# A change to a kernel

A Trainium2 kernel in raw Bass. Each change is traced through the code before it is run; then its result is given, and at the end why.

## The inputs

From the reference program:

~~~python
D_MODEL = 1024
BATCH = 1
SEQ = 512
DEPTH = 2
CHUNK = 64
HEAD_DIM = 64
ROT_DIM = HEAD_DIM // 4
ROPE_THETA = 500000.0
N_HEADS_A = 6
N_HEADS_B = 5
N_HEADS_C = 5
WIDTH_A = N_HEADS_A * HEAD_DIM
WIDTH_B = N_HEADS_B * HEAD_DIM
WIDTH_C = N_HEADS_C * HEAD_DIM
MIX_WIDTH = WIDTH_A + WIDTH_B + WIDTH_C
IDX_HEADS = 8
IDX_DIM = 64
TOPK_MAX = 256
PREV_CHUNKS = 8
BAND = (PREV_CHUNKS + 1) * CHUNK
REL_CLIP = 128
Q_BLOCK = 128
N_BRANCH = 3
FFN_HIDDEN = -(-8 * D_MODEL // (3 * 256)) * 256
RMS_EPS = 1e-6
FORGET_BIAS_LO = 2.0
FORGET_BIAS_HI = 6.0
SPLIT_SIZES = (WIDTH_A, WIDTH_A, WIDTH_A, IDX_HEADS * IDX_DIM, IDX_DIM, IDX_HEADS,
               3 * WIDTH_B, 3 * WIDTH_C, N_HEADS_C, N_BRANCH * D_MODEL)
IN_WIDTH = sum(SPLIT_SIZES)
CTX_LEN = 256
GRID_W = 64
POOL_WIDTH = 512
POOL_WINDOWS = (2, 4, 8, 16)
POOL_GROUPS = len(POOL_WINDOWS)
POOL_GC = POOL_WIDTH // POOL_GROUPS
N_HEADS = 4
V_DIM = 2 * HEAD_DIM
QK_WIDTH = N_HEADS * 2 * HEAD_DIM
ROPE_BASE = 10000.0
def setup_inputs(seed=0):
    out = dict(first_inputs(seed))
    for name, value in second_inputs(seed + 1).items():
        if name != "x":
            out[name + "_2"] = value
    return out
def setup_inputs(seed=0):
    import zlib
    import numpy as np
    out = dict(_drawn_inputs(seed))
    spreads = {}
    factors = {'ada_b': 3.679,
     'norm1_g': 4.099,
     'rel_bias': 3.373,
     'g_mix_2': 7.047,
     'g_mlp_2': 3.836,
     'lam_q2_2': 5.216,
     'g_subln_2': 8.0}
    for name, (base, spread) in spreads.items():
        noise = np.random.default_rng([zlib.crc32(name.encode()), seed]).standard_normal(out[name].shape)
        drawn = base * np.exp(spread * noise) if base else spread * noise
        out[name] = __import__('jax').numpy.asarray(drawn.astype(out[name].dtype))
    for name, factor in factors.items():
        out[name] = (out[name] * factor).astype(out[name].dtype)
    return out
~~~

## The kernel

This version passes the check below. Parts that the changes do not touch are left out, as marked.

~~~python
from contextlib import ExitStack, contextmanager
import numpy as np
import concourse.bass as bass
from concourse import mybir
from concourse.alu_op_type import AluOpType as ALU
F32 = mybir.dt.float32
F32R = mybir.dt.float32r
BF16 = mybir.dt.bfloat16
I32 = mybir.dt.int32
ACT = mybir.ActivationFunctionType
AX = mybir.AxisListType
P = 128
D = 1024
KT = D // P
T = 512
TT = T // P
TC = 256
TA = TC + T
HD = 64
CHUNK = 64
EPS = 1e-6
NEG = -1.0e30
TAKEN = -3.0e38
TOPK = min(256, T // 4)
HA, HB, HC, HI = 6, 5, 5, 8
WA, WB, WC = HA * HD, HB * HD, HC * HD
OQA, OKA, OVA = 0, WA, 2 * WA
OQI = 3 * WA
OKI = OQI + HI * HD
OWI = OKI + HD
OB = OWI + HI
OC = OB + 3 * WB
OF = OC + 3 * WC
OG = OF + HC
INW = OG + 3 * D
FFN = -(-8 * D // 768) * 256
TILES = ([OQA + P * i for i in range(6)] + [OQI + P * i for i in range(4)] + [OKI]
         + [o + P * i for o in (OB, OB + WB, OC, OC + WC) for i in range(3)] + [OF])
TA0, TQI, TKI, TB0, TC0, TF = 0, 6, 10, 11, 17, 23
REL = 128
NH2 = 4
POOLW = 512
WINDOWS = (2, 4, 8, 16)
INW2 = 2048
DFF = 4 * D
DEPTH = 2
PAD = 8
UPAD = TA + 4 * PAD
REL_ROW = 512
SLOT = 9 * 2 * P
CREDIT = 4096
class Progress:
    def __init__(self, nc, sem, engine=None, step=1):
        self.sem, self.step, self.steps = sem, step, 0
        self.count = CREDIT
        (engine or nc.sync).sem_inc(sem, self.count)
    def after(self, instruction):
        instruction.then_inc(self.sem, self.step)
        self.builder.waiting.pop(id(self.engine), None)
        self.count = self.count + self.step
        self.steps += self.step
        return (self, self.count, self.steps)
class Buffer:
    def __init__(self, writer):
        self.writer, self.last = writer, []
class Builder:
    def __init__(self, nc, plan):
        self.nc, self.plan, self.n_loops = nc, plan, 0
        self.ctx = ExitStack()
        self.marks = []
        self.counters, self.seen, self.waiting = [], {}, {}
        self.pe = self.counter("pe_done", nc.tensor)
        self.act = self.counter("act_done", nc.scalar)
        self.dve = self.counter("dve_done", nc.vector)
        self.pool = self.counter("pool_done", nc.gpsimd)
        self.held = self.ctx.enter_context(nc.semaphore("held"))
    def counter(self, name, engine=None, step=1):
        c = Progress(self.nc, self.ctx.enter_context(self.nc.semaphore(name)), engine, step)
        c.engine, c.builder = engine, self
        self.counters.append(c)
        return c
    def wait(self, engine, *tokens):
        for token in tokens:
            if token is None:
                continue
            if isinstance(token, list):
                self.wait(engine, *token)
                continue
            counter, count, steps = token
            key = (id(engine), id(counter))
            if steps is not None and self.seen.get(key, -1) >= steps:
                continue
            waiting = self.waiting.setdefault(id(engine), set())
            if not isinstance(count, int) and id(counter) in waiting:
                self.hold(engine)
                waiting.clear()
            engine.wait_ge(counter.sem, count)
            waiting.add(id(counter))
            if not isinstance(count, int) and engine not in (self.nc.tensor, self.nc.scalar):
                self.hold(engine)
                waiting.clear()
            if steps is not None:
                self.seen[key] = steps
    def mark(self, name):
        self.marks.append((name, self.nc.next_id()))
    def hold(self, engine):
        engine.sem_inc(self.held, 1)
    def acquire(self, buffer):
        self.wait(buffer.writer, *buffer.last)
    @contextmanager
    def loop(self, trips, buffers, engines=None):
        key = self.n_loops
        self.n_loops += 1
        plan = self.plan.get(key, {})
        for b in buffers:
            self.acquire(b)
        if engines is None:
            self.hold(self.nc.tensor)
        start = [(c, c.count, c.steps) for c in self.counters]
        at = {id(c): n for n, (c, _, _) in enumerate(start)}
        before = [b.last for b in buffers]
        seen = dict(self.seen)
        delta = plan.get("delta", [0] * len(start))
        ends = plan.get("ends", [None] * len(buffers))
        kw = {} if engines is None else {"engines": engines}
        with self.nc.Fori(0, trips, **kw) as i:
            self.seen = {}
            for (c, count, _), d in zip(start, delta):
                if d:
                    c.count = count + i * d
            carried = []
            for b, end in zip(buffers, ends):
                if end is not None:
                    b.last = [(start[n][0], start[n][1] + i * delta[n] + (off - delta[n]), None)
                              for n, off in end]
                else:
                    b.last = list(b.last)
                carried.append(b.last)
            yield i
            found = [c.steps - s for c, _, s in start]
            now = []
            for b, was in zip(buffers, carried):
                now.append(None if b.last is was else
                           [(at[id(c)], steps - start[at[id(c)]][2]) for c, _, steps in b.last])
            self.plan[key] = {"delta": found, "ends": now}
        for (c, count, steps), d in zip(start, found):
            c.count = count + trips * d
            c.steps = steps + trips * d
        for b, end, was in zip(buffers, now, before):
            b.last = was if end is None else [
                (start[n][0], start[n][1] + (trips - 1) * found[n] + off,
                 start[n][2] + (trips - 1) * found[n] + off) for n, off in end]
        self.seen = seen
def dyn(ap, index):
    if isinstance(index, int):
        return ap[:, index]
    got = ap[:, bass.ds(index, 1)]
    if len(got.shape) == 3:
        return got.rearrange("p a n -> p (a n)")
    return got
def program(nc, plan, a, n_first=2, n_second=2):
# ... lines 162 to 165 left out
    def sb(scope, name, shape, dt=F32):
        names[name] = names.get(name, 0) + 1
        if names[name] > 1:
            name = f"{name}_{names[name]}"
        return scope.enter_context(nc.sbuf_tensor(name, shape, dt))
    top = b.ctx
    X = sb(top, "x", [P, KT, TA])
    raw = sb(top, "raw_weights", [P, 2, SLOT])
# ... lines 174 to 184 left out
    psum = top.enter_context(nc.psum_tensor("psum", [P, 8 * 512], F32))
    bank = [psum[:, 512 * n:512 * n + 512] for n in range(8)]
    bank_use = [Buffer(tensor) for _ in range(8)]
    arrived = [b.counter(f"weights_arrived{r}", step=16) for r in range(2)]
    loaded = [b.counter(f"small_load{n}", step=16) for n in range(8)]
    loads = [0]
    raw_use = [Buffer(sync), Buffer(sync)]
    split_use = [Buffer(gpsimd), Buffer(gpsimd)]
    ring = [0]
    def load(dst, src):
        loads[0] += 1
        return loaded[loads[0] % 8].after(sync.dma_start(dst, src))
    def fetch(kt, cols, pieces):
        r = ring[0] % 2
        ring[0] += 1
        view = raw[:, r, 0:kt * cols].rearrange("p (k n) -> p k n", k=kt)
        b.acquire(raw_use[r])
        for ks, cs, rows, src in pieces:
            token = arrived[r].after(sync.dma_start(view[0:rows, ks, cs], src))
        return r, view, token
    def weights(kt, cols, pieces):
        r, _, token = fetch(kt, cols, pieces)
# ... lines 207 to 217 left out
    def rows_of(w, l, r0, kt, c0, cols):
        if l is None:
            v = w[r0:r0 + kt * P] if isinstance(r0, int) else w[bass.ds(r0, kt * P)]
        else:
            v = w[bass.ds(l, 1)].rearrange("l r c -> (l r) c") if not isinstance(l, int) else w[l]
            v = v[r0:r0 + kt * P] if isinstance(r0, int) else v[bass.ds(r0, kt * P)]
        v = v.rearrange("(k p) c -> p k c", p=P)
        return v[:, :, c0:c0 + cols] if isinstance(c0, int) else v[:, :, bass.ds(c0, cols)]
    def matrix(w, l, c0, cols, kt=KT, r0=0):
        return weights(kt, cols, [(slice(0, kt), slice(0, cols), P, rows_of(w, l, r0, kt, c0, cols))])
    def product(out, stationary, moving, first, last):
        (sh, sl), (mh, ml) = stationary, moving
        tensor.matmul(out, sh, mh, start=first, stop=False)
        tensor.matmul(out, sh, ml, start=False, stop=False)
        return tensor.matmul(out, sl, mh, start=False, stop=last)
# ... lines 233 to 249 left out
    START = t_init
    def all_done(*engines):
        for e in engines:
            for c in (pe, act, dve):
                if c.steps:
                    b.wait(e, (c, c.count, c.steps))
    def condition(sources):
        with ExitStack() as s:
            cin = sb(s, "cond_in", [P, 2, KT])
            sg = sb(s, "cond_sigmoid", [P, 2, KT])
            all_done(sync, vector)
            t = [load(cin[:, m, :], src) for m, src in enumerate(sources)]
            z = dve.after(vector.memset(cond[:], 0.0))
            m = len(sources)
            b.wait(scalar, t)
            t = act.after(scalar.activation(sg[:, 0:m, :], cin[:, 0:m, :], ACT.Sigmoid))
            b.wait(vector, t, z)
            for n in range(m):
                dve.after(vector.tensor_tensor(cond[:, :, n], cin[:, n, :], sg[:, n, :], ALU.mult))
            all_done(sync)
    def ada(w, bias, l, m):
        with ExitStack() as s:
            rows = sb(s, "ada_rows", [P, 2, 512])
            bcol = sb(s, "ada_bias", [P, 48])
            row_use = Buffer(scalar)
            all_done(sync, scalar, vector, tensor)
            t_b = load(bcol[:], bias)
            b.wait(vector, t_b)
            with b.loop(6, [*raw_use, *bank_use[0:4], row_use]) as i:
                for half in range(2):
                    b.acquire(bank_use[half])
                    for q in range(2):
                        c0 = i * 1024 + (half * 2 + q) * 256
                        r, view, t = fetch(KT, 256, [(slice(0, KT), slice(0, 256), P,
                                                      rows_of(w, l, 0, KT, c0, 256))])
                        b.wait(tensor, t)
                        for kk in range(2):
                            for g in range(4):
                                ins = tensor.matmul(bank[half][32 * g:32 * g + 32, 256 * q:256 * q + 256],
                                                    cond[:, 4 * kk + g, :], view[:, 4 * kk + g, :],
                                                    start=kk == 0, stop=kk == 1, tile_position=(0, 32 * g))
                        t_rows = pe.after(ins)
                        raw_use[r].last = [t_rows]
                    b.wait(scalar, t_rows)
                    if half == 0:
                        b.acquire(row_use)
                    t_copy = act.after(scalar.copy(rows[:, half, :], bank[half][:, :]))
                    bank_use[half].last = [t_copy]
                    b.acquire(bank_use[2 + half])
                    b.wait(tensor, t_copy)
                    for n in range(4):
                        ins = tensor.matmul(bank[2 + half][:, n * m:n * m + m], rows[:, half, n * P:n * P + P],
                                            sel[:, 0:m], start=n == 0, stop=n == 3, skip_group_check=True)
                    t_cols = pe.after(ins)
                    b.wait(vector, t_cols)
                    bc = bcol[:, bass.ds(i * 8 + half * 4, 4)]
                    for mm in range(m):
                        t_mod = dve.after(vector.tensor_tensor(
                            mod[:, bass.ds(i * 8 + half * 4, 4), mm],
                            bank[2 + half][:, 0:4 * m].rearrange("p (n m) -> p n m", m=m)[:, :, mm], bc, ALU.add))
                    bank_use[2 + half].last = [t_mod]
                    if half == 1:
                        row_use.last = [t_cols]
            all_done(vector, scalar, tensor, sync)
    def norm_scales(g, sc, sh, m):
        b.wait(vector, (dve, dve.count, dve.steps))
        t = dve.after(vector.scalar_tensor_tensor(out=col[:, 0, :, m], in0=mod[:, sc * 8:sc * 8 + 8, m], scalar=1.0,
                                                  in1=g, op0=ALU.add, op1=ALU.mult))
        t = dve.after(vector.tensor_copy(col[:, 1, :, m], mod[:, sh * 8:sh * 8 + 8, m]))
        return t
    def mean_square(s, x0, x1, tmp, sq_use, src=None):
        n = x1 - x0
        rstd = tmp["rstd"][:, 0:n]
        b.acquire(bank_use[7])
        for k in range(KT):
            q = k % 2
            b.acquire(sq_use[q])
            t = act.after(scalar.activation(tmp["sq"][:, q, 0:n], X[:, k, x0:x1], ACT.Square))
            b.wait(tensor, t)
            t = pe.after(tensor.matmul(bank[7][:, 0:n], meanm, tmp["sq"][:, q, 0:n], start=k == 0, stop=k == KT - 1))
            sq_use[q].last = [t]
        b.wait(scalar, t)
        t = act.after(scalar.activation(rstd, bank[7][:, 0:n], ACT.Sqrt, bias=eps[:, 0:1]))
        bank_use[7].last = [t]
        b.wait(vector, t)
        t = dve.after(vector.reciprocal(rstd, rstd))
        b.wait(vector, t)
        return rstd
# ... lines 338 to 360 left out
    def split_out(hi, lo, value, token):
        b.wait(scalar, token)
        t = act.after(scalar.copy(hi, value))
        b.wait(vector, t, token)
        return dve.after(vector.tensor_tensor(lo, value, hi.bitcast(F32), ALU.subtract))
# ... lines 366 to 379 left out
    def natural(slot, c, n, h, tok0, bk, o0=0):
        r, hi, lo, ready = slot
        b.wait(tensor, ready)
        b.acquire(bank_use[bk])
        for k in range(KT):
            xh, xl = h(k)
            ins = product(bank[bk][:, o0:o0 + n], (xh[:, tok0:tok0 + P], xl[:, tok0:tok0 + P]),
                          (hi[:, k, c:c + n], lo[:, k, c:c + n]), k == 0, k == KT - 1)
        t = pe.after(ins)
        split_use[r].last = [t]
        return t
    ALLBUF = [*raw_use, *split_use, *bank_use]
# ... lines 392 to 399 left out
    def h1(k):
        return hh[:, k, :], hl[:, k, :]
    def rope_tables():
        with ExitStack() as s:
# ... lines 404 to 410 left out
            def step(ins):
                t = dve.after(ins)
                b.wait(vector, t)
                return t
# ... lines 415 to 421 left out
            for quarter, out in ((0.25, ropec), (0.0, ropes)):
                step(vector.tensor_scalar(turns[:], ang[:], float(1.0 / tau), quarter, ALU.mult, ALU.add))
                step(vector.tensor_scalar(turns[:], turns[:], magic, None, ALU.add))
                step(vector.tensor_scalar(turns[:], turns[:], magic, None, ALU.subtract))
                src = ang
                for part in parts:
                    step(vector.scalar_tensor_tensor(out=red[:], in0=turns[:], scalar=-part, in1=src[:],
                                                     op0=ALU.mult, op1=ALU.add))
                    src = red
                if quarter:
                    step(vector.tensor_scalar(red[:], red[:], float(np.pi / 2), None, ALU.add))
                t = step(vector.tensor_scalar(red[:], red[:], 3.14159, -3.14159, ALU.min, ALU.max))
                b.wait(scalar, t)
                t = act.after(scalar.activation(out[:], red[:], ACT.Sin))
                b.wait(vector, t)
            step(vector.tensor_scalar(ropes[:], ropes[:], small[:, 0, 1:2], None, ALU.mult))
            all_done(sync, scalar, tensor)
    def rope(t_in, x, cos, sin, tmp, tmp_use, bk, perm=perm):
        b.wait(tensor, t_in)
        b.acquire(bank_use[bk])
        t = pe.after(tensor.matmul(bank[bk][:, 0:x.shape[1]], perm, x, start=True, stop=True))
        b.wait(vector, t)
        b.acquire(tmp_use)
        t1 = dve.after(vector.tensor_tensor(tmp, bank[bk][:, 0:x.shape[1]], sin, ALU.mult))
        bank_use[bk].last = [t1]
        t2 = dve.after(vector.tensor_tensor(x, x, cos, ALU.mult))
        b.wait(vector, t1, t2)
        t3 = dve.after(vector.tensor_tensor(x, x, tmp, ALU.add))
        tmp_use.last = [t3]
        return t3
    def first_layer(l):
        wi = a["w_in"]
        all_done(sync)
        t_cols = load(pcol[:], a["cols1"][bass.ds(l, 1)].rearrange("l p n -> (l p) n"))
        b.mark("ada1")
        ada(a["ada_w"], a["ada_b_cols"][bass.ds(l, 1)].rearrange("l p n -> (l p) n"), l, 1)
        bt = pcol[:, 2 * KT:2 * KT + len(TILES)]
        bg = pcol[:, 2 * KT + len(TILES):]
        b.wait(vector, t_cols)
        b.wait(scalar, t_cols)
# ... lines 462 to 470 left out
        with ExitStack() as s:
# ... lines 472 to 567 left out
            t = dve.after(vector.memset(maska[:, 0, 0:P], 0.0))
            b.wait(vector, t)
            dve.after(vector.memset(maska[0:CHUNK, 0, CHUNK:P], NEG))
            all_done(tensor, vector, scalar, sync)
        qk = sb(att, "qk", [P, 6, T])
        val = sb(att, "values", [P, TT, WA])
        bval = sb(att, "value_bias", [P, WA])
# ... lines 575 to 580 left out
        fcol = sb(att, "forget_columns", [P, TT, HC])
        def project(o_q, o_k, o_v, n_heads, tile0, with_rope, extra=0):
            nt = 3
            all_done(sync, vector, scalar, tensor)
            t_b = load(bval[:, 0:n_heads * HD], a["b_in"][bass.ds(l, 1), o_v:o_v + n_heads * HD].to_broadcast((P, n_heads * HD)))
            tmp_use = Buffer(vector)
            n = 0
            ts = []
            for which, o in ((0, o_q), (1, o_k)):
                for c0, cols in ((0, 256), (256, 128)):
                    slot = matrix(wi, l, o + c0, cols)
                    for q in range(cols // P):
                        tile = which * 3 + (c0 // P) + q
                        bk = n % 4
                        n += 1
                        t = transposed(slot, q * P, h1, [(0, T)], [bk])
                        b.wait(vector, t)
                        t = dve.after(vector.tensor_scalar(qk[:, tile, :], bank[bk][:, :], bt[:, tile0 + tile:tile0 + tile + 1],
                                                           HD ** -0.5 if which == 0 else 1.0, ALU.add, ALU.mult))
                        bank_use[bk].last = [t]
                        if with_rope:
                            ts.append((t, tile))
            if with_rope:
                for t, tile in ts:
                    b.wait(vector, t)
                    rope(t, qk[:, tile, :], ropec[:], ropes[:], biast[:, 0, :], tmp_use, 5 + tile % 2)
            wv = n_heads * HD
            b.wait(vector, t_b)
            for c0 in (0, 256):
                cols = min(256, wv - c0) + (extra if c0 else 0)
                nv = min(256, wv - c0)
                slot = matrix(wi, l, o_v + c0, cols)
                for n in range(TT):
                    t = natural(slot, 0, nv, h1, n * P, n)
                    b.wait(vector, t)
                    t = dve.after(vector.tensor_tensor(val[:, n, c0:c0 + nv], bank[n][:, 0:nv], bval[:, c0:c0 + nv], ALU.add))
                    bank_use[n].last = [t]
            return slot, nv
        def attend(n_heads, tile0, kind):
            all_done(tensor, vector, scalar, sync)
            logit_use = [Buffer(vector), Buffer(vector)]
            prob_use = [Buffer(scalar), Buffer(scalar)]
            probt_use = [Buffer(scalar), Buffer(scalar)]
            bias_use = [Buffer(vector if kind == "B" else scalar) for _ in range(2)]
            relt_use = Buffer(sync)
            units = [(h, i) for h in range(n_heads) for i in range(TT)]
            st = {}
            def prepare(h):
                if kind == "B":
                    b.acquire(relt_use)
                    src = a["rel"]
                    t = load(relt[:], bass.AP(src.tensor, l * (HB * REL_ROW) + h * REL_ROW, [[1, P], [1, 384]]))
                    b.wait(vector, t)
                    b.acquire(bias_use[h % 2])
                    bt_ = biast[:, h % 2, :]
                    t1 = dve.after(vector.tensor_copy(bt_[:, 256:512], relt[:, 256:0:-1]))
                    t2 = dve.after(vector.tensor_copy(bt_[:, 0:256], relt[:, 383:384].to_broadcast((P, 256))))
                    b.wait(vector, t1, t2)
                    t = dve.after(vector.memset(bt_[0:CHUNK, 448:512], NEG))
                    b.wait(vector, t)
                    relt_use.last = [t]
                if kind == "C":
                    b.acquire(bank_use[6 + h % 2])
                    st["nf", h] = pe.after(tensor.matmul(bank[6 + h % 2][:, :], negsel[0:HC, h, :], frow[0:HC, 2, :],
                                                         start=True, stop=True))
# ... lines 646 to 706 left out
            def normalise(u):
                h, i = units[u]
                w = (i + 1) * P
                q = u % 2
                rs, rr = stat[:, u % 4, 1:2], stat[:, u % 4, 2:3]
                b.wait(vector, st["e", u])
                t = dve.after(vector.reciprocal(rr, rs))
                b.wait(vector, t)
                t = dve.after(vector.tensor_scalar(prob[:, q, 0:w], prob[:, q, 0:w], rr, None, ALU.mult))
                b.wait(tensor, t)
                bk = 2 + q
                b.acquire(bank_use[bk])
                for j in range(i + 1):
                    ins = tensor.transpose(bank[bk][:, j * P:j * P + P], prob[:, q, j * P:j * P + P], ident)
                t = pe.after(ins)
                prob_use[q].last = [t]
                b.wait(scalar, t)
                b.acquire(probt_use[q])
                t = act.after(scalar.copy(probt[:, q, 0:w], bank[bk][:, 0:w]))
                bank_use[bk].last = [t]
                st["t", u] = t
            def values(u):
                h, i = units[u]
                q = u % 2
                p0 = HD * (h % 2)
                ob = 4 + (h // 2) % 2
                b.wait(tensor, st["t", u])
                if h % 2 == 0 and i == 0:
                    b.acquire(bank_use[ob])
                for j in range(i + 1):
                    ins = tensor.matmul(bank[ob][p0:p0 + HD, i * P:i * P + P], val[:, j, h * HD:h * HD + HD],
                                        probt[:, q, j * P:j * P + P], start=j == 0, stop=j == i)
                t = pe.after(ins)
                probt_use[q].last = [t]
                if i == TT - 1 and (h % 2 == 1 or h == n_heads - 1):
                    n = p0 + HD
                    tile = tile0 + h // 2
                    t = split_out(oh[0:n, tile, :], ol[0:n, tile, :], bank[ob][0:n, :], t)
                    bank_use[ob].last = [t]
            for u in range(len(units) + 2):
                if u < len(units):
                    scores(u)
                    soften(u)
                if 1 <= u <= len(units):
                    normalise(u - 1)
                if u >= 2:
                    values(u - 2)
            all_done(tensor, vector, scalar, sync)
        b.mark("projA")
        project(OQA, OKA, OVA, HA, TA0, True)
        b.mark("attA")
# ... lines 758 to 793 left out
        ys = ExitStack()
        yh = sb(ys, "y_hi", [P, KT, T], F32R)
        yl = sb(ys, "y_lo", [P, KT, T], F32R)
        all_done(tensor, vector, scalar, sync)
        with ExitStack() as s:
            gate = sb(s, "gates", [P, 6, T])
            gate_use = [Buffer(scalar) for _ in range(6)]
            acc = gate
            branch_rows = [P, P, P, P, P, HD, P, P, HD]
            branch_start = [0, P, 2 * P, WA, WA + P, WA + 2 * P, WA + WB, WA + WB + P, WA + WB + 2 * P]
            y_use = Buffer(scalar)
            with b.loop(KT // 2, [*ALLBUF, *gate_use]) as jj:
                for br in range(3):
# ... lines 807 to 824 left out
                for q in range(2):
# ... lines 826 to 837 left out
                    for br in range(3):
                        b.wait(vector, tb[br], (act, act.count, act.steps))
                        g = gate[:, 2 * br + q, :]
                        t = dve.after(vector.tensor_tensor(g, bank[2 + 3 * q + br][:, :], g, ALU.mult))
# ... lines 842 to 847 left out
                    t = split_out(dyn(yh, jj * 2 + q), dyn(yl, jj * 2 + q), gate[:, q, :], t)
                    for n in (q, 2 + q, 4 + q):
                        gate_use[n].last = [t]
            all_done(tensor, vector, scalar, sync)
        b.mark("out1")
        residual(a["w_out"], l, lambda k: (yh[:, k, :], yl[:, k, :]), KT, 0, [(TC, TA, 0, 2, 0)])
        ys.close()
# ... lines 855 to 858 left out
        with ExitStack() as s:
# ... lines 860 to 862 left out
            sg = sb(s, "silu", [P, 2, T])
            sg_use = [Buffer(scalar), Buffer(scalar)]
            hid_use = Buffer(scalar)
            wf = a["w_ffn_in"]
            all_done(tensor, vector, scalar, sync)
            for t0, nt in ((0, 8), (8, 8), (16, 6)):
                b.wait(scalar, (pe, pe.count, pe.steps))
                b.wait(vector, (pe, pe.count, pe.steps))
                with b.loop(nt // 2, [*ALLBUF, *sg_use]) as i:
                    for q in range(2):
# ... lines 873 to 887 left out
                        t = split_out(dyn(uh, i * 2 + q), dyn(ul, i * 2 + q), sg[:, q, :], t)
                        sg_use[q].last = [t]
                residual(a["w_ffn_out"], l, lambda k: (uh[:, k, :], ul[:, k, :]), nt, t0 * P, [(TC, TA, 0, 5, 0)])
            all_done(tensor, vector, scalar, sync)
    def residual(w, l, h, kt, r0, segments):
        b.wait(tensor, (dve, dve.count, dve.steps), (act, act.count, act.steps))
        n_seg = len(segments)
        with b.loop(2, ALLBUF) as i:
            for q in range(2):
                slot = matrix(w, l, i * 512 + q * 256, 256, kt=kt, r0=r0)
                for c in range(2):
                    tile = i * 4 + 2 * q + c
                    banks = [(2 * q + c) * n_seg + n for n in range(n_seg)]
                    t = transposed(slot, c * P, h, [(h0, h0 + x1 - x0) for x0, x1, _, _, h0 in segments], banks)
                    b.wait(vector, t)
                    for bk, (x0, x1, m, part, _) in zip(banks, segments):
                        xs = dynx(tile, x0, x1)
                        g = mod[:, bass.ds(part * 8 + tile, 1), m]
                        t = dve.after(vector.scalar_tensor_tensor(out=xs, in0=bank[bk][:, 0:x1 - x0], scalar=g, in1=xs,
                                                                  op0=ALU.mult, op1=ALU.add))
                        bank_use[bk].last = [t]
    def dynx(tile, x0, x1):
        return X[:, bass.ds(tile, 1), x0:x1].rearrange("p a n -> p (a n)")
    def scale_norm(g):
        with ExitStack() as s:
            tmp = {"rstd": sb(s, "rstd_f", [P, 512]), "sq": sb(s, "squares_f", [P, 2, 512])}
            gf = sb(s, "norm_g", [P, KT])
            all_done(sync, vector, scalar, tensor)
            t_g = load(gf[:], g)
            rstd = mean_square(s, TC, TA, tmp, [Buffer(scalar), Buffer(scalar)])
            b.wait(vector, t_g)
            for k in range(KT):
                dve.after(vector.scalar_tensor_tensor(out=X[:, k, TC:TA], in0=X[:, k, TC:TA], scalar=gf[:, k:k + 1],
                                                      in1=rstd, op0=ALU.mult, op1=ALU.mult))
            all_done(sync, vector, scalar, tensor)
    negsel = sb(first, "minus_row_select", [P, HC, P])
    t_ns = load(negsel[0:HC], a["negsel"])
    b.wait(tensor, t_ns)
# ... lines 926 to 943 left out
    def h2(k):
        return gh[:, k, :], gl[:, k, :]
    CTX, TOK = (0, TC), (TC, TA)
    def second_layer(L, last):
        lam0 = 0.8 - 0.6 * float(np.exp(-0.3 * L))
        all_done(sync, vector, scalar, tensor)
        t_c = load(pcol2[:], a["cols2"][L])
        t_l = load(lamr[:], a["lam"][L:L + 1].to_broadcast((P, 4, HD)))
        b.wait(vector, t_c, t_l)
# ... lines 953 to 985 left out
        for part, dst in ((0, u_t), (1, q_t), (2, k_t)):
            chunks = [CTX, TOK] if part == 2 else segs
            for half in range(2):
                slot = matrix(w, L, 512 * part + 256 * half, 256)
                for c in range(2):
# ... lines 991 to 994 left out
                    for bk, (c0, c1) in zip(banks, chunks):
                        if part == 0:
                            o = PAD if c0 == 0 else 3 * PAD
                            t = act.after(scalar.copy(dst[:, n, o + c0:o + c1], bank[bk][:, 0:c1 - c0]))
                        else:
                            t = act.after(scalar.activation(dst[:, n, c0:c1], bank[bk][:, 0:c1 - c0], ACT.Copy,
                                                            scale=HD ** -0.5 if part == 1 else 1.0))
                        bank_use[bk].last = [t]
                    if part:
                        b.wait(vector, t)
                        rope(t, dst[:, n, TC:TA], cos2[:], sin2[:], tmp, tmp_use, 4 + n % 2, perm2[:])
        for half in range(2):
            slot = matrix(w, L, 1536 + 256 * half, 256)
            for n in range(TA // P):
                t = natural(slot, 0, 256, h2, n * P, n % 4)
                b.wait(scalar, t)
                t = act.after(scalar.copy(v_n[:, n, 256 * half:256 * half + 256], bank[n % 4][:, 0:256]))
                bank_use[n % 4].last = [t]
        all_done(vector, scalar, tensor, sync)
        b.mark("pool2")
        with ExitStack() as s:
            wp = sb(s, "w_pool", [P, 4, P])
            s_a, s_b = prob[:, 0, 0:UPAD], prob[:, 1, 0:UPAD]
            t_w = load(wp[:], a["w_pool_2"][L].rearrange("g c d -> c g d"))
            b.wait(tensor, t_w)
            for g, win in enumerate(WINDOWS):
                u = u_t[:, g, :]
                src, dst, other, lo, hi_ = u, s_a, s_b, 1, UPAD
                t = dve.after(vector.tensor_tensor(s_a[:, 1:UPAD], u[:, 0:UPAD - 1], u[:, 1:UPAD], ALU.add))
                cur, nxt = s_a, s_b
# ... lines 1025 to 1033 left out
                for c0, c1 in segs:
# ... lines 1035 to 1047 left out
                    y = probt[:, c0 > 0, 0:c1 - c0]
                    b.wait(scalar, (dve, dve.count, dve.steps))
                    t = act.after(scalar.activation(y, bank[bk][:, 0:c1 - c0], ACT.Copy,
                                                    scale=pcol2[:, 2 * KT + g:2 * KT + g + 1]))
                    bank_use[bk].last = [t]
                    split_out(gh[:, g, c0:c1], gl[:, g, c0:c1], y, t)
            all_done(vector, scalar, tensor, sync)
        b.mark("att2")
        head = sb(att, "head_out", [P, 2, T])
        prob_use = [Buffer(scalar), Buffer(scalar)]
        probt_use = [Buffer(scalar), Buffer(scalar)]
        pair_use = [Buffer(tensor), Buffer(tensor)]
        units = []
        for n in range(NH2):
            if not last:
                units += [(n, t, TC, 0) for t in range(2)]
            units += [(n, t, TA, 1) for t in range(2, TA // P)]
# ... lines 1065 to 1098 left out
        def combine(u):
            n, t, nk, _ = units[u]
            q = u % 2
            rs, rr = stat2[:, u % 4, 2:4], stat2[:, u % 4, 4:6]
            e0, e1 = prob[:, q, 0:nk], prob[:, q, nk:2 * nk]
            b.wait(vector, st["e", u])
            tk = dve.after(vector.reciprocal(rr, rs))
            b.wait(vector, tk)
            tk = dve.after(vector.tensor_scalar(e1, e1, rr[:, 1:2], lams[:, 5:6], ALU.mult, ALU.mult))
            b.wait(vector, tk)
            tk = dve.after(vector.scalar_tensor_tensor(out=e0, in0=e0, scalar=rr[:, 0:1], in1=e1,
                                                       op0=ALU.mult, op1=ALU.add))
            b.wait(tensor, tk)
            for j0 in range(0, nk // P, 4):
                j1 = min(j0 + 4, nk // P)
                b.acquire(bank_use[6])
                for j in range(j0, j1):
                    ins = tensor.transpose(bank[6][:, (j - j0) * P:(j - j0) * P + P], prob[:, q, j * P:j * P + P], ident)
                tk = pe.after(ins)
                b.wait(scalar, tk)
                if j0 == 0:
                    b.acquire(probt_use[q])
                tc_ = act.after(scalar.copy(probt[:, q, j0 * P:j1 * P], bank[6][:, 0:(j1 - j0) * P]))
                bank_use[6].last = [tc_]
            prob_use[q].last = [tk]
            st["t", u] = tc_
        def values(u):
            n, t, nk, is_tok = units[u]
            q = u % 2
            o = (t - 2) * P if is_tok else t * P
            b.wait(tensor, st["t", u])
            if o == 0:
                b.acquire(bank_use[7])
            for j in range(nk // P):
                ins = tensor.matmul(bank[7][:, o:o + P], v_n[:, j, n * P:n * P + P], probt[:, q, j * P:j * P + P],
                                    start=j == 0, stop=j == nk // P - 1)
            tk = pe.after(ins)
            probt_use[q].last = [tk]
            if t == TA // P - 1 or (not is_tok and t == 1):
                w_ = T if is_tok else TC
                c0 = TC if is_tok else 0
                ho, sq = head[:, 0, 0:w_], head[:, 1, 0:w_]
                b.wait(scalar, tk, (dve, dve.count, dve.steps))
                t_o = act.after(scalar.copy(ho, bank[7][:, 0:w_]))
                b.wait(scalar, t_o)
                t_q = act.after(scalar.activation(sq, ho, ACT.Square))
                b.wait(tensor, t_q)
                tk = pe.after(tensor.matmul(bank[7][:, 0:w_], meanm, sq, start=True, stop=True))
                b.wait(scalar, tk)
                tk = act.after(scalar.activation(sq, bank[7][:, 0:w_], ACT.Sqrt, bias=eps[:, 0:1], scale=float(D // P)))
                bank_use[7].last = [tk]
                b.wait(vector, tk)
                tk = dve.after(vector.reciprocal(sq, sq))
                b.wait(vector, tk)
                tk = dve.after(vector.scalar_tensor_tensor(out=ho, in0=ho, scalar=lams[:, 6:7], in1=sq,
                                                           op0=ALU.mult, op1=ALU.mult))
                split_out(gh[:, 4 + n, c0:c0 + w_], gl[:, 4 + n, c0:c0 + w_], ho, tk)
        for u in range(len(units) + 2):
            if u < len(units):
                scores(u)
                soften(u)
            if 1 <= u <= len(units):
                combine(u - 1)
            if u >= 2:
                values(u - 2)
        all_done(vector, scalar, tensor, sync)
        att.close()
        out_segs = [(TC, TA, 0, 2, TC)] if last else [(0, TC, 1, 2, 0), (TC, TA, 0, 2, TC)]
        b.mark("out2")
# ... lines 1168 to 1172 left out
        with ExitStack() as s:
# ... lines 1174 to 1176 left out
            sq = sb(s, "relu_squared", [P, 2, T])
            sq_use = [Buffer(scalar), Buffer(scalar)]
            hid_use = Buffer(scalar)
            all_done(vector, scalar, tensor, sync)
            with b.loop(DFF // D, [*ALLBUF, *sq_use, hid_use]) as chunk:
                b.acquire(hid_use)
                with b.loop(2, [*ALLBUF, *sq_use]) as i:
                    for q in range(2):
                        slot = matrix(a["w_mlp1_2"], L, chunk * D + i * 512 + q * 256, 256)
                        for c in range(2):
                            banks = [(2 * q + c) * len(segs) + n for n in range(len(segs))]
                            t = transposed(slot, c * P, h2, segs, banks)
                            for bk, (c0, c1) in zip(banks, segs):
                                sb_ = bk % 2
                                y = sq[:, sb_, 0:c1 - c0]
# ... lines 1192 to 1196 left out
                                tk = dve.after(vector.tensor_tensor(y, y, y, ALU.mult))
                                dst = i * 4 + (2 * q + c)
                                tk = split_out(uh[:, bass.ds(dst, 1), c0:c1].rearrange("p a n -> p (a n)"),
                                               ul[:, bass.ds(dst, 1), c0:c1].rearrange("p a n -> p (a n)"), y, tk)
                                sq_use[sb_].last = [tk]
                out_segs = [(x0, x1, m, 5, h0) for x0, x1, m, _, h0 in out_segs]
                residual(a["w_mlp2_2"], L, lambda k: (uh[:, k, :], ul[:, k, :]), KT, chunk * D, out_segs)
                hid_use.last = [(pe, pe.count, pe.steps)]
            all_done(vector, scalar, tensor, sync)
    load_t = [load(cos2[:], a["cos2"]), load(sin2[:], a["sin2"]), load(perm2[:], a["perm2"]), load(edge[:], a["edge"])]
    b.wait(vector, *load_t)
    b.wait(tensor, *load_t)
# ... lines 1209 to 1214 left out
    stores = b.counter("stores", step=16)
    all_done(sync)
    for k in range(KT):
        t_out = stores.after(sync.dma_start(out[k], X[:, k, TC:TA]))
    b.wait(sync, t_out)
    return b
def columns(v):
    v = np.asarray(v)
    v = v.reshape(v.shape[:-1] + (v.shape[-1] // P, P))
    return np.ascontiguousarray(np.swapaxes(v, -1, -2))
def swap_matrix(half, span):
    m = np.zeros((P, P), np.float32)
    for r in range(P):
        d = r % HD
        if d < span:
            m[r, r + half if d % (2 * half) < half else r - half] = 1.0
    return m
# ... lines 1232 to 1288 left out
def kernel(**inputs):
# ... lines 1290 to 1292 left out
    def build(plan):
        nc = bacc.Bacc("TRN2", target_bir_lowering=False, num_devices=1)
        a = {n: nc.dram_tensor(f"in_{n}", v.shape, mybir.dt.from_np(v.dtype), kind="ExternalInput").ap()
             for n, v in arrays.items()}
        a["out"] = nc.dram_tensor("out_t", (D, T), F32, kind="ExternalOutput").ap()
        with program(nc, plan, a).ctx:
            pass
        return nc
    plan = {}
# ... lines 1302 to 1306 left out
~~~

## The check

Each version is built for the chip and then run in the instruction-level simulator with its race detector on. The run must end, and the outputs must be finite and agree with the reference within bounds. A version can fail by a data race, a semaphore race, a deadlock, NaN or inf, wrong values, a read of memory that it has not written, or a refusal by the build. The simulator fills memory that was never written with NaN and refuses most reads of bytes that still belong to an earlier tile.

## Change 1, to the kernel above

~~~diff
--- before.py
+++ after.py
@@ -112,16 +112,18 @@
         key = self.n_loops
         self.n_loops += 1
         plan = self.plan.get(key, {})
-        for b in buffers:
-            self.acquire(b)
+        start = [(c, c.count, c.steps) for c in self.counters]
+        at = {id(c): n for n, (c, _, _) in enumerate(start)}
+        delta = plan.get("delta", [0] * len(start))
+        ends = plan.get("ends", [None] * len(buffers))
+        for b, end in zip(buffers, ends):
+            met = {at_end: c.steps + off - delta[at_end] for at_end, off in end or [] for c in [self.counters[at_end]]}
+            if not plan or not all(at[id(c)] in met and steps <= met[at[id(c)]] for c, _, steps in b.last):
+                self.acquire(b)
         if engines is None:
             self.hold(self.nc.tensor)
-        start = [(c, c.count, c.steps) for c in self.counters]
-        at = {id(c): n for n, (c, _, _) in enumerate(start)}
         before = [b.last for b in buffers]
         seen = dict(self.seen)
-        delta = plan.get("delta", [0] * len(start))
-        ends = plan.get("ends", [None] * len(buffers))
         kw = {} if engines is None else {"engines": engines}
         with self.nc.Fori(0, trips, **kw) as i:
             self.seen = {}
@@ -131,7 +133,7 @@
             carried = []
             for b, end in zip(buffers, ends):
                 if end is not None:
-                    b.last = [(start[n][0], start[n][1] + i * delta[n] + (off - delta[n]), None)
+                    b.last = [(start[n][0], start[n][1] + i * delta[n] + (off - delta[n]), start[n][2] + off - delta[n])
                               for n, off in end]
                 else:
                     b.last = list(b.last)
@@ -193,7 +195,7 @@
     ring = [0]
     def load(dst, src):
         loads[0] += 1
-        return loaded[loads[0] % 8].after(sync.dma_start(dst, src))
+        return loaded[loads[0] % 8].after(scalar.dma_start(dst, src))
     def fetch(kt, cols, pieces):
         r = ring[0] % 2
         ring[0] += 1
@@ -257,7 +259,7 @@
         with ExitStack() as s:
             cin = sb(s, "cond_in", [P, 2, KT])
             sg = sb(s, "cond_sigmoid", [P, 2, KT])
-            all_done(sync, vector)
+            all_done(scalar, vector)
             t = [load(cin[:, m, :], src) for m, src in enumerate(sources)]
             z = dve.after(vector.memset(cond[:], 0.0))
             m = len(sources)
@@ -266,13 +268,13 @@
             b.wait(vector, t, z)
             for n in range(m):
                 dve.after(vector.tensor_tensor(cond[:, :, n], cin[:, n, :], sg[:, n, :], ALU.mult))
-            all_done(sync)
+            all_done(scalar, tensor)
     def ada(w, bias, l, m):
         with ExitStack() as s:
             rows = sb(s, "ada_rows", [P, 2, 512])
             bcol = sb(s, "ada_bias", [P, 48])
             row_use = Buffer(scalar)
-            all_done(sync, scalar, vector, tensor)
+            all_done(scalar, vector, tensor)
             t_b = load(bcol[:], bias)
             b.wait(vector, t_b)
             with b.loop(6, [*raw_use, *bank_use[0:4], row_use]) as i:
@@ -310,7 +312,7 @@
                     bank_use[2 + half].last = [t_mod]
                     if half == 1:
                         row_use.last = [t_cols]
-            all_done(vector, scalar, tensor, sync)
+            all_done(vector, scalar, tensor)
     def norm_scales(g, sc, sh, m):
         b.wait(vector, (dve, dve.count, dve.steps))
         t = dve.after(vector.scalar_tensor_tensor(out=col[:, 0, :, m], in0=mod[:, sc * 8:sc * 8 + 8, m], scalar=1.0,
@@ -435,7 +437,7 @@
                 t = act.after(scalar.activation(out[:], red[:], ACT.Sin))
                 b.wait(vector, t)
             step(vector.tensor_scalar(ropes[:], ropes[:], small[:, 0, 1:2], None, ALU.mult))
-            all_done(sync, scalar, tensor)
+            all_done(scalar, tensor)
     def rope(t_in, x, cos, sin, tmp, tmp_use, bk, perm=perm):
         b.wait(tensor, t_in)
         b.acquire(bank_use[bk])
@@ -451,7 +453,7 @@
         return t3
     def first_layer(l):
         wi = a["w_in"]
-        all_done(sync)
+        all_done(scalar)
         t_cols = load(pcol[:], a["cols1"][bass.ds(l, 1)].rearrange("l p n -> (l p) n"))
         b.mark("ada1")
         ada(a["ada_w"], a["ada_b_cols"][bass.ds(l, 1)].rearrange("l p n -> (l p) n"), l, 1)
@@ -568,7 +570,7 @@
             t = dve.after(vector.memset(maska[:, 0, 0:P], 0.0))
             b.wait(vector, t)
             dve.after(vector.memset(maska[0:CHUNK, 0, CHUNK:P], NEG))
-            all_done(tensor, vector, scalar, sync)
+            all_done(tensor, vector, scalar)
         qk = sb(att, "qk", [P, 6, T])
         val = sb(att, "values", [P, TT, WA])
         bval = sb(att, "value_bias", [P, WA])
@@ -581,7 +583,7 @@
         fcol = sb(att, "forget_columns", [P, TT, HC])
         def project(o_q, o_k, o_v, n_heads, tile0, with_rope, extra=0):
             nt = 3
-            all_done(sync, vector, scalar, tensor)
+            all_done(vector, scalar, tensor)
             t_b = load(bval[:, 0:n_heads * HD], a["b_in"][bass.ds(l, 1), o_v:o_v + n_heads * HD].to_broadcast((P, n_heads * HD)))
             tmp_use = Buffer(vector)
             n = 0
@@ -617,12 +619,12 @@
                     bank_use[n].last = [t]
             return slot, nv
         def attend(n_heads, tile0, kind):
-            all_done(tensor, vector, scalar, sync)
+            all_done(tensor, vector, scalar)
             logit_use = [Buffer(vector), Buffer(vector)]
             prob_use = [Buffer(scalar), Buffer(scalar)]
             probt_use = [Buffer(scalar), Buffer(scalar)]
             bias_use = [Buffer(vector if kind == "B" else scalar) for _ in range(2)]
-            relt_use = Buffer(sync)
+            relt_use = Buffer(scalar)
             units = [(h, i) for h in range(n_heads) for i in range(TT)]
             st = {}
             def prepare(h):
@@ -751,7 +753,7 @@
                     normalise(u - 1)
                 if u >= 2:
                     values(u - 2)
-            all_done(tensor, vector, scalar, sync)
+            all_done(tensor, vector, scalar)
         b.mark("projA")
         project(OQA, OKA, OVA, HA, TA0, True)
         b.mark("attA")
@@ -794,7 +796,7 @@
         ys = ExitStack()
         yh = sb(ys, "y_hi", [P, KT, T], F32R)
         yl = sb(ys, "y_lo", [P, KT, T], F32R)
-        all_done(tensor, vector, scalar, sync)
+        all_done(tensor, vector, scalar)
         with ExitStack() as s:
             gate = sb(s, "gates", [P, 6, T])
             gate_use = [Buffer(scalar) for _ in range(6)]
@@ -848,7 +850,7 @@
                     t = split_out(dyn(yh, jj * 2 + q), dyn(yl, jj * 2 + q), gate[:, q, :], t)
                     for n in (q, 2 + q, 4 + q):
                         gate_use[n].last = [t]
-            all_done(tensor, vector, scalar, sync)
+            all_done(tensor, vector, scalar)
         b.mark("out1")
         residual(a["w_out"], l, lambda k: (yh[:, k, :], yl[:, k, :]), KT, 0, [(TC, TA, 0, 2, 0)])
         ys.close()
@@ -864,7 +866,7 @@
             sg_use = [Buffer(scalar), Buffer(scalar)]
             hid_use = Buffer(scalar)
             wf = a["w_ffn_in"]
-            all_done(tensor, vector, scalar, sync)
+            all_done(tensor, vector, scalar)
             for t0, nt in ((0, 8), (8, 8), (16, 6)):
                 b.wait(scalar, (pe, pe.count, pe.steps))
                 b.wait(vector, (pe, pe.count, pe.steps))
@@ -888,7 +890,7 @@
                         t = split_out(dyn(uh, i * 2 + q), dyn(ul, i * 2 + q), sg[:, q, :], t)
                         sg_use[q].last = [t]
                 residual(a["w_ffn_out"], l, lambda k: (uh[:, k, :], ul[:, k, :]), nt, t0 * P, [(TC, TA, 0, 5, 0)])
-            all_done(tensor, vector, scalar, sync)
+            all_done(tensor, vector, scalar)
     def residual(w, l, h, kt, r0, segments):
         b.wait(tensor, (dve, dve.count, dve.steps), (act, act.count, act.steps))
         n_seg = len(segments)
@@ -912,14 +914,14 @@
         with ExitStack() as s:
             tmp = {"rstd": sb(s, "rstd_f", [P, 512]), "sq": sb(s, "squares_f", [P, 2, 512])}
             gf = sb(s, "norm_g", [P, KT])
-            all_done(sync, vector, scalar, tensor)
+            all_done(vector, scalar, tensor)
             t_g = load(gf[:], g)
             rstd = mean_square(s, TC, TA, tmp, [Buffer(scalar), Buffer(scalar)])
             b.wait(vector, t_g)
             for k in range(KT):
                 dve.after(vector.scalar_tensor_tensor(out=X[:, k, TC:TA], in0=X[:, k, TC:TA], scalar=gf[:, k:k + 1],
                                                       in1=rstd, op0=ALU.mult, op1=ALU.mult))
-            all_done(sync, vector, scalar, tensor)
+            all_done(vector, scalar, tensor)
     negsel = sb(first, "minus_row_select", [P, HC, P])
     t_ns = load(negsel[0:HC], a["negsel"])
     b.wait(tensor, t_ns)
@@ -946,7 +948,7 @@
     CTX, TOK = (0, TC), (TC, TA)
     def second_layer(L, last):
         lam0 = 0.8 - 0.6 * float(np.exp(-0.3 * L))
-        all_done(sync, vector, scalar, tensor)
+        all_done(vector, scalar, tensor)
         t_c = load(pcol2[:], a["cols2"][L])
         t_l = load(lamr[:], a["lam"][L:L + 1].to_broadcast((P, 4, HD)))
         b.wait(vector, t_c, t_l)
@@ -1010,7 +1012,7 @@
                 b.wait(scalar, t)
                 t = act.after(scalar.copy(v_n[:, n, 256 * half:256 * half + 256], bank[n % 4][:, 0:256]))
                 bank_use[n % 4].last = [t]
-        all_done(vector, scalar, tensor, sync)
+        all_done(vector, scalar, tensor)
         b.mark("pool2")
         with ExitStack() as s:
             wp = sb(s, "w_pool", [P, 4, P])
@@ -1051,7 +1053,7 @@
                                                     scale=pcol2[:, 2 * KT + g:2 * KT + g + 1]))
                     bank_use[bk].last = [t]
                     split_out(gh[:, g, c0:c1], gl[:, g, c0:c1], y, t)
-            all_done(vector, scalar, tensor, sync)
+            all_done(vector, scalar, tensor)
         b.mark("att2")
         head = sb(att, "head_out", [P, 2, T])
         prob_use = [Buffer(scalar), Buffer(scalar)]
@@ -1161,7 +1163,7 @@
                 combine(u - 1)
             if u >= 2:
                 values(u - 2)
-        all_done(vector, scalar, tensor, sync)
+        all_done(vector, scalar, tensor)
         att.close()
         out_segs = [(TC, TA, 0, 2, TC)] if last else [(0, TC, 1, 2, 0), (TC, TA, 0, 2, TC)]
         b.mark("out2")
@@ -1177,7 +1179,7 @@
             sq = sb(s, "relu_squared", [P, 2, T])
             sq_use = [Buffer(scalar), Buffer(scalar)]
             hid_use = Buffer(scalar)
-            all_done(vector, scalar, tensor, sync)
+            all_done(vector, scalar, tensor)
             with b.loop(DFF // D, [*ALLBUF, *sq_use, hid_use]) as chunk:
                 b.acquire(hid_use)
                 with b.loop(2, [*ALLBUF, *sq_use]) as i:
@@ -1202,7 +1204,7 @@
                 out_segs = [(x0, x1, m, 5, h0) for x0, x1, m, _, h0 in out_segs]
                 residual(a["w_mlp2_2"], L, lambda k: (uh[:, k, :], ul[:, k, :]), KT, chunk * D, out_segs)
                 hid_use.last = [(pe, pe.count, pe.steps)]
-            all_done(vector, scalar, tensor, sync)
+            all_done(vector, scalar, tensor)
     load_t = [load(cos2[:], a["cos2"]), load(sin2[:], a["sin2"]), load(perm2[:], a["perm2"]), load(edge[:], a["edge"])]
     b.wait(vector, *load_t)
     b.wait(tensor, *load_t)
~~~

### Trace

1. The diff, hunk by hunk.
- `loop`, entry: `start`, `at`, `delta`, `ends` move up. The acquire of each buffer becomes conditional on `met`. It touches raw, split and bank buffers and the scoped `*_use` buffers.
- `loop`, body: carried tokens get a step number instead of `None`, which touches `seen`.
- `load`: the DMA moves from `sync` to `scalar`, on semaphores `small_load0..7`.
- `condition`, `ada`, `rope_tables`, `first_layer`, `project`, `attend`, the gate section, both FFN sections, `scale_norm`, `second_layer`, pool: `sync` leaves `all_done`; `scalar` replaces it where it was absent. `condition` gains `tensor` at its end.
- `attend`: `relt_use` has writer `scalar`.

2. Is a skipped acquire still covered at trip 0? The skip needs `steps <= met[...]`, with met = `c.steps + off - delta`. The carried token at `i` = 0 has count `start + off - delta`, the same number in the count scale. Example from `ada`: one trip adds to pe one token per fetch (4) and one `t_cols` per half (2), so delta is 6. In half 0 pe reaches 1, 2 and 3; in half 1 it reaches 4, 5 and 6. `raw_use[1]` ends at off 5, so its carried token is start-1. `row_use` ends at off 6, so its token is start+0. If an older raw token has steps start-1, the first fetch of that slot waits for the same value. If it has steps start, the condition is false and the old acquire is issued. An `end` of None leaves `met` empty, so any nonempty `last` still acquires. Trip 3 waits for start+18-1 and trip 5 for start+30-1, as before. No trip-0 value exceeds start, so no wait is unreachable.

3. Could a buffer rely on the loop-entry acquire because its body never acquires it? In `ada`, `fetch` has `b.acquire(raw_use[r])`, and the banks and `row_use` each have an acquire before the first write. `rows` half 1 is written after the half-0 acquire, whose token (off 6) is the last read of both halves. In the MLP loop, `b.acquire(hid_use)` stands at the top. The acquires of `gate_use`, `sg_use`, `sq_use` and `split_use` are in lines left out; the first three follow an `all_done` on tensor, vector and scalar before their first loop. For the later silu passes, vector and scalar still wait for pe explicitly. `natural` acquires its bank; `transposed` is not shown.

4. Can a numbered carried token be dropped wrongly through `seen`? Inside a body, `self.seen = {}` starts each trace. A token of this trip with steps start+x has count start+i*delta+x. A carried token has steps start+off-delta and count start+i*delta+off-delta. Both use one scale, so a recorded larger step implies a larger waited value on every trip. The danger would be a token made before the loop with absolute count and waited in the body: it would mark a step near start while proving only the trip-0 value. In `ada`, `t_b` is waited before the loop. In `residual`, the `(dve, ...)` and `(act, ...)` waits precede the loop. In the gate loop, `(act, act.count, act.steps)` uses the count rebased with `i * d`. No printed body waits for an absolute token.

5. Nested loops: chunk contains the `i` loop and then `residual`. After the inner loop, `b.last` gets `start + (trips - 1) * found + off` in both scales, and `c.steps` becomes `steps + trips * d`. With 2 trips and a per-trip delta d, that is start+d+off against a counter at start+2d. At the `residual` loop, met is compared against those numbers. A carried `hid_use` has pe steps at the end of a chunk, so its offset from start equals delta and its trip-0 token is start. `self.seen = seen` restores an outer-relative map, consistent again. `None` steps would break `steps <= met`, but the second edit removes the only place that made them.

6. Loads on scalar: is each destination free? `bcol`, `bval`, `gf`, `pcol2`, `lamr` and `wp` each follow an `all_done` that includes scalar. `cos2` and its fellows follow the final scope waits and are waited by vector and tensor; the engine-wide waits in the preceding function ends still contain scalar. `cond_in` follows `all_done(scalar, vector)`. `condition` now ends with scalar waited. The DMA's issuing engine therefore took over each wait that sync held. Loads in left-out lines cannot be followed.

7. `relt` by hand: head 0 loads with `relt_use.last` empty; vector waits the load, copies twice, memsets, and leaves its dve token. Head 1: `b.acquire(relt_use)` has scalar ordered after that dve value, by its own wait or an earlier one, then the DMA is issued. Is this a cycle? Vector's head-0 work depends on scalar instructions issued earlier than this acquire, never later, as far as printed. Head 4 is the same. No cycle closes.

8. Sync leaves `all_done`. What did it guard? Printed sync DMAs are now `fetch` into `raw` and the final stores. `raw` lives in `top`, is never freed in mid-kernel, and `raw_use` orders its reuse. The stores keep `all_done(sync)`. Early prefetch across a section boundary touches only `raw[:, r]` after its last reader. A scoped tile is not reachable from sync any more.

9. Semaphore `small_load{n}`: the 4096 credit is still issued by `sync.sem_inc`, since the engine is None, while the 16 now come from a scalar-issued DMA. A wait for 4112 needs both 4096 and 16 in whatever order they land, so neither alone can satisfy it. Reuse after 8 loads: here scalar must be ordered after the first load's arrival before it issues the ninth load. For `relt` the chain is vector wait, dve token, scalar acquire; for the others it is `all_done` on scalar. The Trainium skill (DMA: Bandwidth & Descriptors) warns that two DMAs in flight on one semaphore can fill each other's count, and these chains prevent that where printed. The start-up loads are left out, and their number is not known.

10. Legality: the same skill page lists scalar as an HWDGE issuer for plain copies, and these loads neither cast nor transpose in the printed calls. `scalar` waits with a register count take no `hold`, unlike sync. In `all_done` the pe, act and dve waits are on three different counters, and `waiting` forces a hold on a repeat. The DMA counter's `after` pops the key of engine None, not scalar's; that leaves entries and can only add holds. Whether a register wait directly before a scalar DMA with a register address builds is not decided by printed lines, though `wait_ge` is issued before the DMA on the same in-order sequencer.

11. Weighing: no certain fault was found. The riskiest new access is the scalar-issued load into reused scoped bytes such as `bcol`, closed by `all_done(scalar, vector, tensor)` just before `load(bcol[:], bias)`. The skipped acquires are closed by `steps <= met[at[id(c)]]` together with the carried wait. What remains is left-out loads and in-loop acquires, a possible race, and the credit now coming from another engine than the loads. The forecast is a pass.

Verdict before the run: it passes the check (chance of passing: 76 in 100).

### Result

The version failed with a data race.

~~~text
RaceCondition: Single-core race (core 0)
WRITE(raw_weights) without proper synchronization with prior op WRITE(raw_weights) that updates weights_arrived0 to 4128, but this WRITE only waited on weights_arrived0 >= 4112. Both are SDMA packets (numbered per (queue, engine) ring, over the whole run, in the order their producers registered them): prior is packets on HWDGE queue of SP (qSPDynamicHW) engines 0,1,2,3,4,5,6,7,8,9,10,11,12,13,14,15 (#2 on engine 0); current is packets on HWDGE queue of SP (qSPDynamicHW) engines 0,1,2,3,4,5,6,7,8,9,10,11,12,13,14,15 (#4 on engine 0): same ring (engine 0), but no packet from #2 up to (not includ [cut]
Prior Instruction I-371 :  SP DMACopy out=[dt.float32@raw_weights_set:[[4608, 128], [256, 8], [1, 256]], R64[SP_bcreg0_lo:SP_bcreg0_hi]] in=[dt.float32@in_ada_w_set:R[SP_tmp_369][[6144, 128], [786432, 8], [1, 256]], R64[SP_bcreg0_lo:SP_bcreg0_hi]] queue=qSPDynamicHW mode=Copy oob_is_err=True cce_op=AluOpType.bypass single_packet=False ant_dge_precooked=True  update:S[weights_arrived0]+=16
Current Instruction I-260 :  SP DMACopy out=[dt.float32@raw_weights_set:[[4608, 128], [256, 8], [1, 256]], R64[SP_bcreg0_lo:SP_bcreg0_hi]] in=[dt.float32@in_ada_w_set:R[SP_tmp_258][[6144, 128], [786432, 8], [1, 256]], R64[SP_bcreg0_lo:SP_bcreg0_hi]] queue=qSPDynamicHW mode=Copy oob_is_err=True cce_op=AluOpType.bypass single_packet=False ant_dge_precooked=True  update:S[weights_arrived0]+=16
~~~

## Trying a fix

Prior I-371 raises weights_arrived0 to 4128; current I-260 is covered only to 4112. The message is cut after "not includ". Ring packets #2 and #4 fit `ada`'s third fetch and the next trip's first, both slot 0. `raw_use[0]` ends at pe offset 4 of delta 6, so the changed carried token has steps start-2, formerly None. pe likely starts at 0 (left-out lines); then -2, and slot 1's -1, satisfy `self.seen.get(key, -1) >= steps` although `seen` is empty. Both waits vanish on every trip. Sync's last coverage for slot 0 is the half-0 pe token, behind weights_arrived0 >= 4112. A missing entry must never cover a token. Mending `wait` serves every loop, including outer ones with larger deltas, and keeps the numbered tokens.

~~~diff
--- before.py
+++ after.py
@@ -89,5 +89,5 @@
             counter, count, steps = token
             key = (id(engine), id(counter))
-            if steps is not None and self.seen.get(key, -1) >= steps:
+            if steps is not None and key in self.seen and self.seen[key] >= steps:
                 continue
             waiting = self.waiting.setdefault(id(engine), set())
~~~

With no entry recorded, sync now waits for start + 6i - 2 on pe before slot 0 and start + 6i - 1 before slot 1. On trip 1 the first proves that the matmuls behind weights_arrived0 >= 4128 ended. Trip 0 is satisfied by the credit, so no deadlock arises. Later drops still need a recorded step on the same scale. Left-out loads now issued by scalar, or a left-out body wait on an older token, remain the main risk. A pass is likely. Chance of passing: 82 in 100.

The patched version passed the check.

The pass confirms that an unseen entry had let a token with steps of -1 or less through; it does not show that pe starts at 0, which the try guessed from left-out lines. "Both waits vanish" needs that 0; at 1 only slot 0's goes, and I-260 still races. The patch cures the fault and restores only waits that the default of -1 had dropped. The patched version was not run on a chip; the loads moved to scalar passed only together with the patch.

## Why change 1 failed

The rule that decides the case is in `wait`: the default of -1 stands for "nothing seen", yet it compares as a proven step. Before the change the carried steps were `None`, so the comparison was never reached and the wait was always issued.

A chip could be harmed too. SP could overwrite weights that TensorE has yet to read, and the Trainium skill (DMA: Bandwidth & Descriptors) says the same queue does not order two DMAs' writes.

The trace in hindsight. Step 2 had the deciding numbers and stopped short. It derived delta 6 and "`raw_use[1]` ends at off 5, so its carried token is start-1", then took the case of an older raw token, where "the first fetch of that slot waits for the same value". It never put a small start into the expression, nor computed `raw_use[0]`, whose offset of 4 gives start-2. With pe at 0, its sentence "Trip 3 waits for start+18-1 and trip 5 for start+30-1, as before" is false.

Step 4 asked whether `seen` could drop a carried token. It tested recorded values ("a recorded larger step implies a larger waited value") and not the unrecorded case, although the line with the default is printed in `wait`. The printed code of `condition` counts only act, dve and loads, which was a reason to try pe at 0.

Steps 3 and 8 then relied on an acquire whose wait was dropped: "`fetch` has `b.acquire(raw_use[r])`" and "`raw_use` orders its reuse". Step 11 counted "the carried wait" as closing the skipped acquires; for `raw_use[0]` it was not issued.

To carry over. When a change gives tokens a computed step number that an "already seen" test compares with a default, evaluate it with the counter at 0: start + off - delta can be negative and equal or fall below the sentinel, which removes the wait from every trip of the loop.
